# A change to a kernel

A Trainium2 kernel in Tile. Each change is traced through the code before it is run; then its result is given, and at the end why.

## The inputs

From the reference program:

~~~python
D_MODEL = 1024
BATCH = 1
SEQ = 256
DEPTH = 1
MEM_LEN = 256
EPS = 1e-6
S5_WIDTH = 512
S5_GROUP = 16
S5_GROUPS = S5_WIDTH // S5_GROUP
S5_STATE = 64
SGU_WIDTH = 1024
SGU_HEADS = 8
SGU_HEAD_DIM = SGU_WIDTH // SGU_HEADS
CHUNK = 128
XATTN_HEADS = 4
XATTN_HEAD_DIM = D_MODEL // XATTN_HEADS
D_FF = ((8 * D_MODEL // 3 + 255) // 256) * 256
OFF_U = S5_WIDTH
OFF_V = OFF_U + SGU_WIDTH
OFF_GA = OFF_V + SGU_WIDTH
OFF_GB = OFF_GA + D_MODEL
IN_COLS = OFF_GB + D_MODEL
DEPTH_2 = 2
GRID_W = 64
CTX_LEN = 256
HEAD_DIM = 64
BRANCH_WIDTH = D_MODEL // 2
FOURIER_GROUP_DIM = 64
FOURIER_GROUPS = BRANCH_WIDTH // FOURIER_GROUP_DIM
CONV_WIDTH = BRANCH_WIDTH
CONV_KERNEL = 31
GQA_Q_HEADS = BRANCH_WIDTH // HEAD_DIM
GQA_GROUP = 4
GQA_KV_HEADS = GQA_Q_HEADS // GQA_GROUP
DIFF_QK_DIM = HEAD_DIM
DIFF_V_DIM = 2 * HEAD_DIM
DIFF_HEADS = BRANCH_WIDTH // DIFF_V_DIM
N_BRANCH = 4
FFN_HIDDEN = -(-8 * D_MODEL // (3 * 256)) * 256
ROPE_BASE = 10000.0
Q_BLOCK = 128
LN_EPS = 1e-5
def setup_inputs(seed=0):
    out = dict(first_inputs(seed))
    for name, value in second_inputs(seed + 1).items():
        if name != "x":
            out[name + "_2"] = value
    return out
def setup_inputs(seed=0):
    import zlib
    import numpy as np
    out = dict(_drawn_inputs(seed))
    spreads = {}
    factors = {'mix_norm_g': 4.762,
     's5_lam_re': 8.0,
     's5_lam_im': 3.506,
     's5_log_step': 3.547,
     's5_b_re': 4.925,
     's5_b_im': 4.935,
     's5_c_re': 4.946,
     's5_c_im': 4.872,
     'sgu_ln_g': 8.0,
     'sgu_ln_b': 8.0,
     'sgu_bias': 7.574,
     'xattn_norm_g': 8.0,
     'mem_norm_g': 8.0,
     'ffn_norm_g': 3.892,
     'norm_mix_2': 8.0,
     'conv_b_2': 8.0,
     'conv_ln_g_2': 8.0,
     'conv_ln_b_2': 8.0,
     'q_norm_2': 8.0,
     'k_norm_2': 8.0,
     'lam_q1_2': 4.222,
     'lam_k1_2': 3.076,
     'lam_q2_2': 3.802,
     'lam_k2_2': 5.47,
     'diff_norm_2': 8.0,
     'norm_ffn_2': 6.851,
     'final_norm_2': 2.904}
    for name, (base, spread) in spreads.items():
        noise = np.random.default_rng([zlib.crc32(name.encode()), seed]).standard_normal(out[name].shape)
        drawn = base * np.exp(spread * noise) if base else spread * noise
        out[name] = __import__('jax').numpy.asarray(drawn.astype(out[name].dtype))
    for name, factor in factors.items():
        out[name] = (out[name] * factor).astype(out[name].dtype)
    return out
~~~

## The kernel

This version passes the check below. Parts that the changes do not touch are left out, as marked.

~~~python
import math
from contextlib import ExitStack
import numpy as np
import concourse.bass as bass
import concourse.tile as tile
from concourse import mybir
from concourse._compat import with_exitstack
F32 = mybir.dt.float32
F32R = mybir.dt.float32r
I32 = mybir.dt.int32
AF = mybir.ActivationFunctionType
ALU = mybir.AluOpType
ADD, SUB, MUL, MAX = ALU.add, ALU.subtract, ALU.mult, ALU.max
# ... lines 14 to 23 left out
WMAX = 1024
# ... lines 25 to 101 left out
def _prep(a):
# ... lines 103 to 133 left out
    for l in range(2):
# ... lines 135 to 142 left out
        o[f"ada{l}"] = np.ascontiguousarray(a["w_ada_2"][l].T)
# ... lines 144 to 150 left out
class Prog:
    def __init__(self, ctx, tc, t, voff, dbg):
        self.ctx, self.tc, self.nc, self.t, self.voff, self.dbg = ctx, tc, tc.nc, t, voff, dbg
        pool = lambda name, bufs, **k: ctx.enter_context(tc.tile_pool(name=name, bufs=bufs, **k))
# ... lines 155 to 162 left out
        self.due, self.mod, self.chain = 0, {}, None
# ... lines 164 to 171 left out
    def extra(self, es, pages):
        self.pxp = es.enter_context(self.tc.tile_pool(name="more", bufs=pages))
    def res(self, name, dt=F32):
        return self.rp.tile([128, PAGE], dt, tag="res", bufs=2, name=name)
# ... lines 176 to 179 left out
        return self.pgp.tile([128, PAGE], dt, tag="pg", name=name)
# ... lines 181 to 186 left out
    def t512(self, name, dt=F32, tag="n"):
        return self.tp.tile([128, 512], dt, tag=tag, bufs=self.NT[tag], name=name)
# ... lines 189 to 191 left out
    def ps(self, name, tag="pm"):
        return self.pp.tile([128, 512], F32, tag=tag, bufs=self.NP[tag], name=name)
# ... lines 194 to 203 left out
    def ts(self, out, a, s1, s2, op0, op1=None):
        if op1 is None:
# ... lines 206 to 211 left out
    def wload(self, src, kc, full=False):
        nc = self.nc
        n = src.shape[-1]
        if full:
            w = self.load(self.wp.tile([128, WMAX], F32, tag="wl", name="wf", bufs=3)[:, :n], src)
            return w.rearrange("p (k n) -> p k n", k=kc)
        raw = self.wp.tile([128, WMAX], F32, tag="wr", name="wr", bufs=3)[:, :n]
        nc.sync.dma_start(out=raw, in_=src)
        hi = self.wp.tile([128, WMAX], F32R, tag="wh", name="wh", bufs=3)[:, :n]
        lo = self.wp.tile([128, WMAX], F32R, tag="wl", name="wl", bufs=3)[:, :n]
        nc.scalar.copy(hi, raw)
        self.tt(lo, raw, hi.bitcast(F32), SUB)
# ... lines 224 to 233 left out
    def proj_fm(self, parts, rhs, n_tok, evac, blocks=None, tiles=None, groups=None, full=False, first=None):
        nt = parts[0][0].shape[3] // parts[0][1] // 128
        ks = [(p, b, k) for p, (src, kc) in enumerate(parts) for b in range(src.shape[1]) for k in range(kc)]
        whole = groups is None
        if whole:
            per = 512 // n_tok
            if tiles is None:
                tiles = [(c, j) for c in (range(parts[0][0].shape[0]) if blocks is None else blocks) for j in range(nt)]
            groups = [[(c, j, 0, n_tok) for c, j in tiles[i:i + per]] for i in range(0, len(tiles), per)]
        use = {}
        for gi, grp in enumerate(groups):
            for x in grp:
                use[x[0]] = gi
        w = {} if first is None else {(0, 0, 0): first}
        for gi, grp in enumerate(groups):
# ... lines 249 to 251 left out
            for jj, (c, j, _, _) in enumerate(grp):
                s = slice(j * 128, j * 128 + 128)
                for ki, (p, b, k) in enumerate(ks):
# ... lines 255 to 270 left out
    def proj_wide(self, parts, rhs, evac, blocks=None):
        nc = self.nc
        nt = parts[0][0].shape[3] // parts[0][1] // 128
        for c in range(parts[0][0].shape[0]) if blocks is None else blocks:
# ... lines 275 to 277 left out
            for j in range(nt):
# ... lines 279 to 281 left out
                for k, (h, l) in enumerate(ks):
# ... lines 283 to 306 left out
    def rsqrt(self, x, n, eps, chained=False):
# ... lines 308 to 314 left out
        for _ in range(3):
# ... lines 316 to 321 left out
    def ssq_add(self, st, hv, g=None):
# ... lines 323 to 325 left out
        def square(out):
            if g is None:
# ... lines 328 to 332 left out
        if w == 256:
            q = self.tp.tile([128, 256], F32, tag="q", bufs=2, name="q")
# ... lines 335 to 356 left out
    def means(self, st, parts):
        st["ps"] = st["share"]["ps"] if st["share"] else self.ps("ss", st["tag"])
        c = st["col"]
        for tt in range(2):
            for j, a in enumerate(parts):
# ... lines 362 to 366 left out
    def bcast_rows(self, cols, out=None):
        nc = self.nc
        if out is None:
# ... lines 370 to 374 left out
    def norm_apply(self, hk, rb, g, hi, lo, shift=None):
# ... lines 376 to 379 left out
        if shift is None:
# ... lines 381 to 385 left out
    def norm256(self, h, g, name, st, page=None, rb=None):
        if rb is None:
# ... lines 388 to 417 left out
    def sincos(self, x, n):
        tl = lambda nm: self.sp.tile([128, 64], F32, tag="sm", name=nm)[:, :n]
        k, r, u, s, c = tl("sk"), tl("sr"), tl("su"), tl("ss"), tl("sc")
# ... lines 421 to 436 left out
        for _ in range(2):
# ... lines 438 to 461 left out
    def s5_tables(self):
# ... lines 463 to 496 left out
        B = [s5.tile([128, 32, 16], F32, name=f"B{i}") for i in range(2)]
# ... lines 498 to 500 left out
        tmp = [self.t512("bt", F32, "e").rearrange("p (g c) -> p g c", g=32) for _ in range(4)]
        kb = [x.unsqueeze(2).broadcast_to([128, 32, 16]) for x in (kr, ki)]
        bb = [self.bc[i].rearrange("p (g c) -> p g c", g=32) for i in range(2)]
        self.cmul(B, bb, kb, tmp)
        wide = lambda nm: self.t512(nm, F32, "e")
        for (o0, a0, n, b0) in ((2, 1, 1, 1), (3, 1, 2, 2), (5, 1, 4, 4)):
            tmp = [wide("qt")[:, :n * 32].rearrange("p (k g) -> p k g", k=n) for _ in range(4)]
# ... lines 508 to 522 left out
        for _ in range(3):
# ... lines 524 to 537 left out
        for m in (1, 2, 4, 8, 16):
            bb = [x.unsqueeze(2).broadcast_to([128, 32, m]) for x in (ec, es)]
            A = [E[i][:, :, 0:m] for i in range(2)]
            tmp = [wide("rt")[:, :m * 32].rearrange("p (g k) -> p g k", k=m) for _ in range(4)]
            self.cmul([E[i][:, :, m:2 * m] for i in range(2)], A, bb, tmp)
# ... lines 543 to 552 left out
    def s5_F(self, gq):
        nc = self.nc
        F = [self.s5b.tile([128, 4, 9, 16], F32, tag="F", bufs=4, name=f"F{i}") for i in range(2)]
# ... lines 556 to 562 left out
        t1, t3 = [self.t512("ft", F32, "h").rearrange("p (g t c) -> p g t c", g=4, t=8) for _ in range(2)]
# ... lines 564 to 596 left out
    def s5_E(self, gq):
# ... lines 598 to 600 left out
        bb = [self.B[i][:, g].unsqueeze(2).broadcast_to(sh) for i in range(2)]
        pb = [self.PE[i][:, g].unsqueeze(3).broadcast_to(sh) for i in range(2)]
        v4 = lambda x: x.rearrange("p (g t c) -> p g t c", g=4, t=8)
        t1, t3 = [v4(self.s5b.tile([128, 512], F32, tag="et", name="et")) for _ in range(2)]
        E = [self.t512("E", F32, "e") for i in range(2)]
        self.tt(t1, bb[1], pb[1], MUL, nc.gpsimd)
        self.tt(t3, bb[1], pb[0], MUL, nc.gpsimd)
        self.tt(v4(E[0]), bb[0], pb[0], MUL)
        self.tt(v4(E[1]), bb[0], pb[1], MUL)
# ... lines 610 to 620 left out
    def s5_states(self, xa2):
# ... lines 622 to 646 left out
        for hf in range(2):
            V = self.pp.tile([128, 2, 512], F32, tag="sc", bufs=1, name="V")
# ... lines 649 to 667 left out
            if X is None:
# ... lines 669 to 687 left out
            for i, op in ((0, SUB), (1, ADD)):
                a, b = [v3(self.s5b.tile([128, 512], F32, tag="et", name="mt")) for _ in range(2)]
# ... lines 690 to 771 left out
        wh, wl = [x[:, 0] for x in self.wload(self.t["sgu_w"], 1)]
# ... lines 773 to 799 left out
    def first_mixer(self, h, x, room):
        nc, t = self.nc, self.t
        with ExitStack() as es:
            self.sp = es.enter_context(self.tc.tile_pool(name="small", bufs=16))
            self.s5 = es.enter_context(self.tc.tile_pool(name="s5", bufs=1))
            self.s5b = es.enter_context(self.tc.tile_pool(name="s5b", bufs=2))
            self.s5a = es.enter_context(self.tc.tile_pool(name="s5a", bufs=1))
# ... lines 807 to 825 left out
            rbs = self.tp.tile([128, 256], F32, tag="q", bufs=2, name="rbs")
# ... lines 827 to 873 left out
            _run(self.proj_fm([(t["w_xa"], 8)], full, 256, ev_xa, full=True, first=w0))
            self.bc = []
            bc = self.res("bc")
            for i, n in enumerate(("s5_bre", "s5_bim", "s5_cre", "s5_cim")):
# ... lines 878 to 883 left out
            _weave((st, 6, 18), (c, 1, 6))
            _weave((st, 1), (lags, 1, 6), (c, 1, 4))
            _weave((lags, 1), (c, 1, 8))
        room()
        _weave((out, 1, 9), (c, 1, 9))
        _run(out)
        _run(c)
    def first_merge(self, h, mn):
# ... lines 892 to 899 left out
        _run(self.proj_fm([(t["w_pa"], 4)], self.k256(self.ya), 256, ev_pa))
        mn = mn()
        st = self.stats()
        _run(self.proj_fm([(t["w_out"], 8)], self.k256((mh, ml)), 256, self.ev_add(h, 0.5, st), groups=self.tail(256)))
        return st, mn
    def ev_add(self, h, scale, st, also=None):
        def ev(n0, cnt, pv, t0=0):
# ... lines 907 to 909 left out
            if also is not None:
# ... lines 911 to 916 left out
    def xattn(self, h, st, mn, later):
# ... lines 918 to 929 left out
        _run(self.proj_fm([(t["w_k"], 8)], self.k256(mn), 256, ev_to(kp)))
        hn = self.norm256(h, self.v("xat_g"), "hx", st, rb=rb)
        lhs = lambda k, tt: tuple(mn[i][:, k * 256 + tt * 128:k * 256 + tt * 128 + 128] for i in range(2))
        _run(self.proj_tm(t["w_v"], 4, lhs, (0, 1), ev_v))
# ... lines 934 to 954 left out
        for i, _ in enumerate(self.proj_fm([(t["w_q"], 8)], self.k256(hn), 256, ev_to(qp))):
            self.fill(2)
            if i:
                next(hg)
        _run(hg)
        st = self.stats()
        _run(self.proj_fm([(t["w_xo"], 8)], self.k256(op), 256, self.ev_add(h, 1.0, st), groups=self.tail(256)))
        return st
    def scores(self, pair, nk, scale, turns=True):
        nc = self.nc
        ps = self.pp.tile([128, 2, 512], F32, tag="sc", bufs=1, name="sc")[:, :, :nk]
        n = len(pair[0][1])
        todo = [[(x, ps[:, x], q[i][a], k[i][b], i == a == b == 0, i == n - 1 and a == 1)
                 for i in range(n) for a, b in ((0, 0), (0, 1), (1, 0))] for x, (q, k) in enumerate(pair)]
# ... lines 969 to 973 left out
        es = [self.t512("e", F32, "e")[:, :nk] for _ in pair]
        for x, e in enumerate(es):
            nc.scalar.activation(e, ps[:, x], AF.Exp, bias=st[:, 2 + x:3 + x], scale=scale, accum_out=st[:, 4 + x:5 + x])
        nc.vector.reciprocal(st[:, 6:8], st[:, 4:6])
        return [(e, st[:, 6 + x:7 + x]) for x, e in enumerate(es)]
    def softmax(self, *args):
# ... lines 980 to 982 left out
        return [e for e, _ in out]
    def transposed(self, e, nkt, alloc):
# ... lines 985 to 987 left out
        for k0 in range(0, nkt, per):
            ps = self.ps("pT", "tr")
            for kk in range(per):
                for tt, x in enumerate(e):
# ... lines 992 to 997 left out
    def swiglu(self, gate, up, down, rhs, n_tok, pages, ev_down, thirds, lead=None, before_down=None):
# ... lines 999 to 1001 left out
        for ti, fs in enumerate(thirds):
# ... lines 1003 to 1006 left out
            def ev_g(n0, cnt, pv, t0=0, rb=None):
                if rb is not None:
# ... lines 1009 to 1015 left out
            def ev_u(n0, cnt, pv, t0=0, rb=None):
                v = gate_ps.pop((n0, t0))
                if rb is not None:
# ... lines 1019 to 1025 left out
            if ti == 0 and n_tok == 512:
                gu = [self.proj_fm([(w, 8)], rhs, n_tok, ev, groups=[[(0, 0, 0, 256)], [(0, 0, 256, 512)]])
                      for w, ev in ((gate, ev_g), (up, ev_u))]
                for _ in range(2):
                    for g in gu:
                        next(g)
                        yield
                _run(*gu)
                lo = 1
            for f in range(lo, len(fs), per):
                r, rb = lead if f == 0 and ti == 0 and lead else (rhs, None)
                blocks = fs[f:f + per]
                yield from self.proj_fm([(gate, 8)], r, n_tok, lambda *a: ev_g(*a, rb=rb), blocks=blocks)
                yield from self.proj_fm([(up, 8)], r, n_tok, lambda *a: ev_u(*a, rb=rb), blocks=blocks)
            r = lambda k: tuple(G[x][k // fpp][:, (k % fpp) * n_tok:(k % fpp + 1) * n_tok] for x in range(2))
            last = ti == len(thirds) - 1
            if last and before_down:
                before_down()
            yield from self.proj_fm(down(ti), r, n_tok, lambda *a: ev_down(ti, *a), groups=self.tail(n_tok) if last else None)
    def swiglu_wide(self, gate, up, down, rhs, page, ev_down, lead=None, before_down=None):
        nc = self.nc
        G = [page(i) for i in range(-(-NF // 4))]
        sums = {}
        def added(which, f, pv, rb):
            if f % 2 == 0:
                sums[which] = self.t512("sm", F32, "g")
            x = sums[which][:, f % 2 * 256:f % 2 * 256 + 256]
            nc.scalar.copy(x, pv[:, 1])
            self.tt(x, pv[:, 0], x, ADD)
            if rb is not None:
                self.tt(x, x, rb, MUL)
            return sums[which]
        def ev_g(f, pv, rb=None):
            x = added(0, f, pv, rb)
            if f % 2:
                th = self.t512("th", F32, "h")
                nc.scalar.activation(th, x, AF.Tanh, scale=0.5)
                self.stt(x, th, 1.0, x, ADD, MUL)
        def ev_u(f, pv, rb=None):
            x = added(1, f, pv, rb)
            if f % 2:
                self.tt(x, x, sums[0], MUL)
                g = G[f // 4].rearrange("p (f x n) -> p x f n", f=4, x=2)[:, :, f % 4 - 1:f % 4 + 1]
                self.split(x.rearrange("p (f n) -> p f n", f=2), g[:, 0], g[:, 1])
        for f in range(0, NF, 2):
            r, rb = lead if f == 0 and lead else (rhs, None)
            yield from self.proj_wide([(gate, 8)], r, lambda *a: ev_g(*a, rb=rb), [f, f + 1])
            yield from self.proj_wide([(up, 8)], r, lambda *a: ev_u(*a, rb=rb), [f, f + 1])
        if before_down:
            before_down()
        yield from self.proj_wide(down, lambda k: G[k // 4][:, k % 4 * 512:k % 4 * 512 + 512], ev_down)
    def hpair(self, name, page=None):
        x = [(page or self.page)(name, F32R) for _ in range(2)]
        at = lambda k: x[k // 4][:, k % 4 * 512:k % 4 * 512 + 512]
        return (lambda k: (at(k)[:, :256], at(k)[:, 256:])), at
    def ffn1(self, h, st, before_down):
        t = self.t
        g = self.v("ffn_g")
        nc = self.nc
        parts, raw = self.hpair("hr")
        for k in range(8):
            x, (hi, lo) = h[:, k * 256:k * 256 + 256], parts(k)
            nc.scalar.mul(hi, x, g[:, k:k + 1])
            self.stt(lo, x, g[:, k:k + 1], hi.bitcast(F32), MUL, SUB)
        rb = self.rs_bcast(st)
        parts, hn = self.hpair("hf")
        for k in range(8):
            self.norm_apply(h[:, k * 256:k * 256 + 256], rb, g[:, k:k + 1], *parts(k))
        self.hold()
        rbs = self.t512("rbs", F32, "n")[:, :256]
        nc.scalar.copy(rbs, rb)
        st = self.stats()
        st2 = self.stats(share=st)
        page = lambda i: (self.xpage if i < 4 else self.page)("G", F32R)
        self.run(self.swiglu_wide(t["w_gate"], t["w_up"], [(t["w_downa"], 8), (t["w_downb"], 6)], hn, page,
                                  self.ev_wide(h, 0.5, [(st, None), (st2, self.v("fin_g"))]), (raw, rbs), before_down), 0.25)
        return st
    def ev_wide(self, h, scale, sts):
        def ev(n, pv):
            s = slice(n * 256, n * 256 + 256)
            c = scale if isinstance(scale, float) else scale[:, n:n + 1]
            for x in range(2):
                self.stt(h[:, s], pv[:, x], c, h[:, s], MUL, ADD)
            if n % 2 or n >= 6:
                for st, g in sts:
# ... lines 1111 to 1120 stand in the diff
            self.due -= 1
            with self.tc.issue_after(self.chain) if self.chain else ExitStack():
                next(self.bg, None)
    def final(self, h, rb, g, out=None):
        for k in range(8):
            s = slice(k * 256, k * 256 + 256)
            self.stt(h[:, s], h[:, s], g[:, k:k + 1], rb, MUL, MUL)
            if out is not None and k % 2:
                s = slice((k - 1) * 256, (k + 1) * 256)
                self.nc.sync.dma_start(out=out[:, s], in_=h[:, s])
    def ada_pool(self, es):
        nc = self.nc
        self.ap = es.enter_context(self.tc.tile_pool(name="ada", bufs=1))
        self.sc = []
        for i in range(2):
            x = self.ap.tile([128, 1024], F32, name=f"silu{i}")
            nc.sync.dma_start(out=x, in_=self.t["c2"][i].partition_broadcast(128))
            for s in (slice(0, 512), slice(512, 1024)):
                th = self.ap.tile([128, 512], F32, tag="aj", bufs=1, name="aj")
                nc.scalar.activation(th, x[:, s], AF.Tanh, scale=0.5)
                self.stt(th, th, 1.0, x[:, s], ADD, MUL)
                self.ts(x[:, s], th, 0.5, None, MUL)
            self.sc.append(x)
# ... lines 1144 to 1159 stand in the diff
            m = self.cp.tile([128, 8], F32, name=f"mod{l}_{what}_{s}")
            self.tt(m, raw[i][:, 0], raw[i][:, 1], ADD)
            self.modulation(l, what, s, m, m)
    def ada_tiles(self, es, n, bufs):
        self.awn = n
        self.awp = es.enter_context(self.tc.tile_pool(name="adaw", bufs=bufs))
    def modulation(self, l, what, s, m, x):
        self.tt(m, x, self.v(f"bada{l}")[:, what * 8:what * 8 + 8], ADD)
        if what in (1, 4):
            g = self.v(f"nmix{l}" if what == 1 else f"nffn{l}")
            self.stt(m, m, 1.0, g, ADD, MUL)
        elif what in (2, 5):
            self.ts(m, m, 0.5, None, MUL)
        self.mod[l, what, s] = m
    def hpages(self, n_tok):
        kpp = PAGE // n_tok
        H = [[self.page("H", F32R) for _ in range(8 // kpp)] for _ in range(2)]
        return lambda k, a, b: tuple(H[x][k // kpp][:, (k % kpp) * n_tok + a:(k % kpp) * n_tok + b] for x in range(2))
    def norm_mod(self, l, what, i, h, rb, at, g=None):
        g = self.mod[l, what + 1, i] if g is None else g
        for k in range(8):
            hi, lo = at(k, i * 256, i * 256 + 256)
            self.norm_apply(h[:, k * 256:k * 256 + 256], rb, g[:, k:k + 1], hi, lo, self.mod[l, what, i][:, k:k + 1])
    def rope(self, x, n_x, out):
        nc = self.nc
        sw = self.ps("sw", "st")[:, :n_x]
        nc.tensor.matmul(sw, lhsT=self.swap, rhs=x[:, :n_x], start=True, stop=True)
        b = self.t512("rb", F32, "h")[:, :n_x]
        self.tt(b, sw, self.rot2[:, 256:512], MUL)
        self.tt(x[:, :n_x], x[:, :n_x], self.rot2[:, 0:256], MUL)
        self.tt(x[:, :n_x], x[:, :n_x], b, ADD)
        self.split(x, out[0], out[1])
    def head_norm(self, l, zs, gs, outs):
        nc = self.nc
        n = [z.shape[1] // 128 for z in zs]
        ps = self.ps("hs", "st")
        col = 0
        for z in zs:
            sq = self.t512("hq", F32, "h")[:, :z.shape[1]]
            nc.scalar.square(sq, z)
            for tt in range(z.shape[1] // 128):
                nc.tensor.matmul(ps[:, col:col + 2], lhsT=sq[:, tt * 128:tt * 128 + 128], rhs=self.bd64,
                                 start=True, stop=True)
                col += 2
        rs = self.rsqrt(ps[:, :col], col, EPS)
        col = 0
        for z, g, out in zip(zs, gs, outs):
            w = z.shape[1]
            rb = self.ps("hb", "tr")
            r = self.t512("hr", F32, "h")
            n = w // 64
            nc.vector.tensor_copy(r[:, :w].rearrange("p (j d) -> p j d", j=n), rs[:, col:col + n].unsqueeze(2).broadcast_to([128, n, 64]))
            for tt in range(w // 128):
                c = slice(tt * 128, tt * 128 + 128)
                nc.tensor.transpose(rb[:, c], r[:, c], self.ident)
                col += 2
            x = self.t512("hx", F32, "h")[:, :w]
            self.stt(x, z, g, rb[:, :w], MUL, MUL)
            self.rope(x, 256, out)
    def values(self, l, at, n):
        nc = self.nc
        vz = self.t512("vz", F32, "g")
        _run(self.proj_fm([(self.t[f"zv{l}"], 8)], lambda k: at(k, 0, 512), 512,
                          lambda n0, cnt, pv: nc.scalar.copy(vz, pv[:, 0]), blocks=[n]))
        ps = self.ps("vT", "tr")
        for tt in range(4):
            c = slice(tt * 128, tt * 128 + 128)
            nc.tensor.transpose(ps[:, c], vz[:, c], self.ident)
        v = [self.kvp.tile([128, 512], F32R, tag="v" + x, bufs=2, name="v" + x) for x in "hl"]
        self.split(ps, *v)
        return v
    def zproj(self, src, block, at, n, kind):
        nc = self.nc
        z = self.t512("z", F32, "g")
        hi, lo = [self.kvp.tile([128, 512], F32R, tag=kind + x, bufs=2, name=kind + x) for x in "hl"]
        _run(self.proj_fm([(src, 8)], lambda k: at(k, 0, n), n,
                          lambda n0, cnt, pv: nc.scalar.copy(z[:, :n], pv[:, 0]), blocks=[block]))
        return z[:, :n], (hi[:, :n], lo[:, :n])
    @staticmethod
    def halved(q, k, c, keys):
        half = lambda x, j, c: [tuple(y[64 * j:64 * j + 64, c] for y in x)]
# ... lines 1241 to 1244 left out
    def gqa(self, l, at, qs, branch):
        nc, t = self.nc, self.t
        nq = 256 * len(qs)
        kz, kp = self.zproj(t[f"zk{l}"], 0, at, 512, "k")
        self.head_norm(l, [kz], [self.v(f"kg{l}")], [kp])
        gv = self.values(l, at, 0)
        for n in range(4):
            z, q = self.zproj(t[f"zq{l}"], n, at, nq, "q")
            self.head_norm(l, [z], [self.v(f"qg{l}")], [q])
            yield
            for i in qs:
                keys = slice(0, 512) if i == 0 else slice(256, 512)
                nk = keys.stop - keys.start
                ops = self.ps("o", "o")
                ov = ops.rearrange("p (j n) -> p j n", j=2)
                es = [self.softmax(self.halved(q, kp, c, keys), nk, 0.125) for c in self.tts(i)]
                for j in range(2):
                    pt = self.transposed([e[j] for e in es], nk // 128, self.pt512)
                    for m in range(nk // 128):
                        kt = keys.start // 128 + m
                        self.mm3(ov[:, j], tuple(x[:, kt * 128:kt * 128 + 128] for x in gv),
                                 pt[m], m == 0, m == nk // 128 - 1)
                    yield
                c = slice(n * nq + i * 256, n * nq + i * 256 + 256)
                for j in range(2):
                    rows = slice(64 * j, 64 * j + 64)
                    self.split(ov[rows, j], branch[0][rows, c], branch[1][rows, c])
    def diff(self, l, at, qs, branch):
        nc, t = self.nc, self.t
        nq = 256 * len(qs)
        for n in range(4):
            zq, dq = self.zproj(t[f"zd{l}"], 2 * n, at, nq, "q")
            zk, dk = self.zproj(t[f"zd{l}"], 2 * n + 1, at, 512, "k")
            self.rope(zq, 256, dq)
            self.rope(zk, 256, dk)
            dv = self.values(l, at, 1 + n)
            yield
            for i in qs:
                keys = slice(0, 512) if i == 0 else slice(256, 512)
                nk = keys.stop - keys.start
                es = [self.scores(self.halved(dq, dk, c, keys), nk, 0.125) for c in self.tts(i)]
                for (e0, r0), (e1, r1) in es:
                    self.ts(e1, e1, r1, self.nlam[l], MUL, MUL)
                    self.stt(e0, e0, r0, e1, MUL, ADD)
                pt = self.transposed([e[0][0] for e in es], nk // 128, self.pt512)
                ops = self.ps("od", "o")[:, :256]
                for m in range(nk // 128):
                    kt = keys.start // 128 + m
                    self.mm3(ops, tuple(x[:, kt * 128:kt * 128 + 128] for x in dv),
                             pt[m], m == 0, m == nk // 128 - 1)
                o = self.t512("od", F32, "h")
                nc.scalar.copy(o[:, :256], ops)
                nc.scalar.square(o[:, 256:], ops)
                ps = self.ps("ds", "st")
                for tt in range(2):
                    nc.tensor.matmul(ps[:, tt:tt + 1], lhsT=o[:, 256 + tt * 128:384 + tt * 128], rhs=self.one128,
                                     start=True, stop=True)
                rs = self.rsqrt(ps[:, :2], 2, EPS)
                rb = self.bcast_rows(rs[:, :2])
                c = slice(n * nq + i * 256, n * nq + i * 256 + 256)
                x = self.t512("dx", F32, "h")[:, :256]
                self.stt(x, o[:, :256], self.dg[l], rb, MUL, MUL)
                self.split(x, branch[0][:, c], branch[1][:, c])
                yield
# ... lines 1309 to 1312 left out
    def fourier(self, qs, branch):
        nc, t, Z = self.nc, self.t, self.Z
        nq = 256 * len(qs)
# ... lines 1316 to 1319 left out
        for i in qs:
            for c0 in (0, 2):
# ... lines 1322 to 1337 left out
                self.split(o, *[x[:, :4 * nq].rearrange("p (c n) -> p c n", c=4)[:, c0:c0 + 2, i * 256:i * 256 + 256] for x in branch])
                yield
    def conv_in(self, l, at, qs):
        nc = self.nc
        nq = 256 * len(qs)
        ns = len(qs)
# ... lines 1344 to 1347 left out
        def ev(n0, cnt, pv):
# ... lines 1349 to 1358 left out
            th = self.t512("cth", F32, "g")[:, :nq].rearrange("p (s n) -> p s n", s=ns)
            nc.scalar.activation(th, g, AF.Tanh, scale=0.5)
            self.stt(uv, th, 1.0, a, ADD, MUL)
        yield from self.proj_fm([(self.t[f"zc{l}"], 8)], lambda k: at(k, 0, nq), nq, ev)
    def conv(self, l, qs, branch):
        nc = self.nc
        ns = len(qs)
        nq = 256 * ns
        cw = self.v(f"cw{l}")
        for c in range(4):
            u = self.U[:, c, 0:ns]
            y = self.cvp.tile([128, 512], F32, tag="cy", bufs=1, name="cy")[:, :nq].rearrange("p (s n) -> p s n", s=ns)
# ... lines 1371 to 1383 left out
        mb = ps[:, :nq]
        for c in range(4):
            nc.tensor.matmul(mb.rearrange("p (s n) -> p s n", s=ns), lhsT=self.one512.broadcast_to([128, 128]), rhs=yf(c), start=c == 0, stop=c == 3)
        acc = self.cvp.tile([128, 512], F32, tag="cy", bufs=1, name="cacc")[:, :nq]
        sv = lambda x: x.rearrange("p (s n) -> p s n", s=ns)
        for c in range(4):
            self.tt(yf(c), yf(c), sv(mb), SUB)
            if c == 0:
                nc.scalar.square(sv(acc), yf(c))
            else:
                q = self.t512("cq")[:, :nq]
                nc.scalar.square(sv(q), yf(c))
                self.tt(acc, acc, q, ADD)
        yield
        ps = self.ps("cv", "st")
        for tt in range(ntt):
            nc.tensor.matmul(ps[:, tt:tt + 1], lhsT=acc[:, tt * 128:tt * 128 + 128], rhs=self.one512, start=True, stop=True)
        rs = self.rsqrt(ps[:, :ntt], ntt, LN_EPS)
        rb = self.bcast_rows(rs)
        for c in range(4):
            self.stt(yf(c), yf(c), self.v(f"clg{l}")[:, c:c + 1], sv(rb), MUL, MUL)
            yield
        branch = self.oc = branch()
        for c in range(4):
            x, th = self.t512("cx")[:, :nq], self.t512("ct")[:, :nq]
            b, hb = self.v(f"clb{l}")[:, c:c + 1], self.hclb[l][:, c:c + 1]
            nc.scalar.activation(sv(th), yf(c), AF.Tanh, bias=hb, scale=0.5)
            nc.scalar.activation(sv(x), yf(c), AF.Identity, bias=b)
            self.stt(x, th, 1.0, x, ADD, MUL)
            s = slice(c * nq, c * nq + nq)
            nc.scalar.mul(branch[0][:, s], x, 0.5)
            self.stt(branch[1][:, s], x, 0.5, branch[0][:, s].bitcast(F32), MUL, SUB)
            yield
    def merge(self, l, b, at, nq, branch, M, first, last):
        nc, t = self.nc, self.t
        per = 512 // nq
        tpp = PAGE // nq
        gts = {}
        def ev_g(n0, cnt, pv):
            g = self.gtp.tile([128, 512], F32, tag="gt", name="gt")
            nc.scalar.activation(g, pv.rearrange("p j n -> p (j n)"), AF.Tanh, scale=0.5)
            gts[n0 % 8] = g
        def ev_b(n0, cnt, pv):
            m = M[0][n0 // tpp][:, (n0 % tpp) * nq:(n0 % tpp + cnt) * nq]
            g = gts.pop(n0)
            p = pv.rearrange("p j n -> p (j n)")
            if first:
                self.stt(m, g, 1.0, p, ADD, MUL)
                return
            self.stt(g, g, 1.0, p, ADD, MUL)
            if not last:
                self.tt(m, m, g, ADD)
            else:
                self.tt(g, m, g, ADD)
                if n0 % tpp == 0:
                    M[1].append((self.page("Mh", F32R), self.page("Ml", F32R)))
                self.split(g, *[x[:, (n0 % tpp) * nq:(n0 % tpp + cnt) * nq] for x in M[1][-1]])
        rb = lambda k: tuple(x[:, k * nq:k * nq + nq] for x in branch)
        for n in range(0, 8, per):
            blocks = list(range(b * 8 + n, b * 8 + n + per))
            yield from self.proj_fm([(t[f"zg{l}"], 8)], lambda k: at(k, 0, nq), nq, ev_g, blocks=blocks)
            yield from self.proj_fm([(t[f"wb{l}"][b], 4)], rb, nq, ev_b,
                                    tiles=[((n + j) // 2, (n + j) % 2) for j in range(per)])
    def mixer(self, l, hs, at, spill, then=None):
        nc, t = self.nc, self.t
        qs = [0] if l == 1 else [0, 1]
        nq = 256 * len(qs)
        with ExitStack() as es:
            new = lambda name, bufs: es.enter_context(self.tc.tile_pool(name=name, bufs=bufs))
            self.kvp, self.cvp, self.gtp, self.ptp = new("kv", 1), new("cv", 1), new("gt", 2), new("pt", 4)
            if l == 0:
                self.ada_tiles(es, 512, 1)
            br = lambda n: (self.page(n + "_hi", F32R), self.page(n + "_lo", F32R)) if nq == 512 else self.halves(n, F32R)
            brr = lambda n: (self.res(n + "_hi", F32R), self.res(n + "_lo", F32R))
            if l == 1:
                _run(self.conv_in(l, at, qs))
                self.Z = self.page("Zh", F32R), self.page("Zl", F32R)
            _run(self.fourier_in(l, at, (0, 1)))
            if l == 0:
                then()
                _run(self.conv_in(l, at, qs))
            of = brr("of")
            _run(self.fourier(qs, of))
# ... lines 1467 to 1480 stand in the diff
            rm = lambda k: tuple(x[:, (k % tpp) * nq:(k % tpp + 1) * nq] for x in M[1][k // tpp])
            sts = [self.stats(("st", "tr")[i]) for i in qs]
            _run(self.proj_fm([(t[f"wo{l}"], 8)], rm, nq, self.ev_res(l, 2, hs, qs, sts), groups=self.tail(nq)))
        return hs, sts
    def ffn2(self, l, hs, sts):
        t = self.t
        last = l == 1
        qs = [0] if last else [0, 1]
        if last:
            parts, both = self.hpair("H")
            self.norm_mod(l, 3, 0, hs[0], self.rs_bcast(sts[0]), lambda k, *_: parts(k))
            st = self.stats()
            _run(self.swiglu_wide(t[f"w1{l}"], t[f"w3{l}"], [(t[f"w2{l}a"], 8), (t[f"w2{l}b"], 6)], both,
                                  lambda i: self.page("G", F32R), self.ev_wide(hs[0], self.mod[l, 5, 0], [(st, None)])))
            return hs, [st]
        nq = 256 * len(qs)
        with ExitStack() as es:
            self.extra(es, 4)
            self.ada_tiles(es, 1024, 2)
            self.bg = _seq(self.ada(0, 5, [0, 1]), *[self.ada(1, x, [0, 1] if x < 2 else [0]) for x in range(6)])
            at = self.hpages(nq)
            for i in qs:
                rb = self.rs_bcast(sts[i])
                self.norm_mod(l, 3, i, hs[i], rb, at)
                self.hold()
            sts = [self.stats(("st", "tr")[i]) for i in qs]
            thirds = [list(range(8)), list(range(8, 16)), list(range(16, 22))]
            ev = self.ev_res(l, 5, hs, qs, sts)
            ev0 = self.ev_res(l, 5, hs, qs, None)
            pages = lambda ti, x, n: [(self.xpage if ti == 1 else self.page)("G", F32R) for i in range(n)]
            down = lambda ti: [(t[f"w2{l}a"][:, ti:ti + 1], 8)] if ti < 2 else [(t[f"w2{l}b"], 6)]
            self.run(self.swiglu(t[f"w1{l}"], t[f"w3{l}"], down, lambda k: at(k, 0, nq), nq, pages,
                                 lambda ti, *a: (ev if ti == len(thirds) - 1 else ev0)(*a), thirds), 0.8)
            _run(self.bg)
        return hs, sts
    def ev_res(self, l, what, hs, qs, sts):
        def ev(n0, cnt, pv, t0=0):
            for j in range(cnt):
                n = n0 + j
                s = slice(n * 256, n * 256 + 256)
                for x in range(pv.shape[2] // 256):
                    i = t0 // 256 + x
                    self.stt(hs[i][:, s], pv[:, j, x * 256:x * 256 + 256], self.mod[l, what, i][:, n:n + 1],
                             hs[i][:, s], MUL, ADD)
                    if sts is not None and (n % 2 or n >= 6):
                        self.ssq_add(sts[i], hs[i][:, (n if n >= 6 else n - 1) * 256:(n + 1) * 256])
        return ev
    def second_start(self):
        nc, t = self.nc, self.t
        ld = lambda n, w: self.cp.tile([128, w], F32, name=n)
        self.swap, self.rot2, self.bd64 = ld("swap", 128), ld("rope", 512), ld("bd64", 2)
        for n, x in (("swap", self.swap), ("rope", self.rot2), ("bd64", self.bd64)):
            nc.sync.dma_start(out=x, in_=t[n])
        self.one128, self.one512 = ld("one128", 1), ld("one512", 1)
        nc.vector.memset(self.one128, 1.0 / 128)
        nc.vector.memset(self.one512, 1.0 / 512)
        lam = self.t512("lam")
        nc.sync.dma_start(out=lam, in_=t["lam"][0].partition_broadcast(128))
        d = self.sp.tile([128, 64], F32, tag="sm", name="ld")[:, :4]
        for l in range(2):
            for j in range(2):
                o = l * 256 + j * 128
                junk = self.sp.tile([128, 64], F32, tag="sm", name="lj")
                nc.vector.scalar_tensor_tensor(junk, lam[:, o:o + 64], 1.0, lam[:, o + 64:o + 128], MUL, MUL,
                                               accum_out=d[:, 2 * l + j:2 * l + j + 1])
        e = self.cexp(d, 4)
        self.nlam, self.dg, self.hclb = [], [], []
        for l in range(2):
            li = 0.8 - 0.6 * math.exp(-0.3 * l)
            x, g, hb = ld(f"nlam{l}", 1), ld(f"dgs{l}", 1), ld(f"hclb{l}", 4)
            self.tt(x, e[:, 2 * l + 1:2 * l + 2], e[:, 2 * l:2 * l + 1], SUB)
            self.ts(x, x, -li, None, ADD)
            self.ts(g, self.v(f"dg{l}"), 1.0 - li, None, MUL)
            self.ts(hb, self.v(f"clb{l}"), 0.5, None, MUL)
            self.nlam.append(x)
            self.dg.append(g)
            self.hclb.append(hb)
def _run(*gens):
    for g in gens:
        for _ in g:
            pass
def _seq(*gens):
    for g in gens:
        yield from g
def _weave(*gens):
    _run(_woven(*gens))
def _woven(*gens):
    live = [[g, n, (m or [1 << 30])[0]] for g, n, *m in gens]
    while live:
        for x in list(live):
            for _ in range(x[1]):
                x[2] -= 1
                if x[2] < 0 or next(x[0], live) is live:
                    live.remove(x)
                    break
                yield
@with_exitstack
def kernel_body(ctx, tc, t, voff, out, dbg=None):
    p = Prog(ctx, tc, t, voff, dbg)
    flat = lambda x: x.rearrange("p k n -> p (k n)")
    h = p.res("hx")
    with ExitStack() as ea:
        with ExitStack() as es:
            mn = []
            def room():
                p.ada_pool(ea)
# ... lines 1587 to 1593 stand in the diff
            p.sp = es.enter_context(tc.tile_pool(name="small2", bufs=8))
            at = [None]
            hc = p.load(p.res("hc"), flat(t["ctx_2"]))
            rbc = p.sp.tile([128, 256], F32, name="rbc", bufs=1)
            tc.nc.scalar.copy(rbc, p.rs_bcast(p.ssq(hc, "tr")))
            st = p.xattn(h, st, mn, p.second_start)
            def context():
                _run(p.bg)
                at[0] = p.hpages(512)
                p.norm_mod(0, 0, 1, hc, rbc, at[0])
            st = p.ffn1(h, st, context)
            at = at[0]
            rs = p.rsqrt(st["ps"][:, :4], 4, EPS, True)
            g = p.tiny.tile([128, 40], F32, tag="tiny", name="g2")[:, :8]
            p.tt(g, p.mod[0, 1, 0], p.v("fin_g"), MUL)
            p.norm_mod(0, 0, 0, h, p.bcast_rows(rs[:, 2:4], st["ps"][:, 256:]), at, g)
            p.Z = p.page("Zh", F32R), p.page("Zl", F32R)
            _run(p.fourier_in(0, at, (2, 3)))
        HD = p.dr.tile([2, 128, PAGE], F32, name="HD")
        def first_out():
# ... lines 1614 to 1620 stand in the diff
    p.dump("l0c", hs[1])
    at = p.hpages(512)
    for i in range(2):
        p.norm_mod(1, 0, i, hs[i], p.rs_bcast(sts[i]), at)
    tc.nc.sync.dma_start(out=HD[1], in_=hs[0])
    hs, sts = p.mixer(1, hs, at, [HD[1]])
    hs, sts = p.ffn2(1, hs, sts)
    p.final(hs[0], p.rs_bcast(sts[0]), p.v("fin2_g"), out)
def kernel(**inputs):
    import concourse.bacc as _bacc
    from concourse.bass_utils import run_bass_kernel_spmd as _run_spmd
    arrays = _prep(inputs)
    voff, _ = _vec_layout(inputs)
    nc = _bacc.Bacc("TRN2", target_bir_lowering=False, num_devices=1)
    aps = {n: nc.dram_tensor(n, v.shape, mybir.dt.from_np(v.dtype), kind="ExternalInput").ap()
           for n, v in arrays.items()}
    out = nc.dram_tensor("out", (128, PAGE), F32, kind="ExternalOutput").ap()
    with tile.TileContext(nc) as tc:
        kernel_body(tc, aps, voff, out)
    r = _run_spmd(nc, [arrays], core_ids=[0])
    o = r.results[0]["out"]
    return np.ascontiguousarray(o.reshape(128, 8, T).transpose(2, 1, 0)).reshape(1, T, D)
~~~

## The check

Each version is built for the chip and then run in the instruction-level simulator with its race detector on. The run must end, and the outputs must be finite and agree with the reference within bounds. A version can fail by a data race, a semaphore race, a deadlock, NaN or inf, wrong values, a read of memory that it has not written, or a refusal by the build. The simulator fills memory that was never written with NaN and refuses most reads of bytes that still belong to an earlier tile. Tile gives a tile its slot at its first write; tiles of one tag take their slots in the order in which the code first writes them, while other ready work may be reordered; a deadlock over slots is found when the kernel is built.

## Change 1, to the kernel above

~~~diff
--- before.py
+++ after.py
@@ -1111,10 +1111,25 @@
                     self.ssq_add(st, h[:, (n if n >= 6 else n - 1) * 256:(n + 1) * 256], g)
         return ev
     def hold(self):
-        self.chain = [i for i in self.nc.cur_bb.bb.instructions if i.engine == mybir.EngineType.DVE][-1]
+        self.chain = self.newest()
+    def newest(self):
+        return next(i for i in reversed(self.nc.cur_bb.bb.instructions) if i.engine == mybir.EngineType.DVE)
+    def paced(self, gen, steps):
+        before = self.newest()
+        while True:
+            now = self.newest()
+            with self.tc.issue_after(before):
+                for _ in range(steps):
+                    if next(gen, gen) is gen:
+                        return
+            before = now
+            yield
     def run(self, gen, rate):
+        _run(self.filled(gen, rate))
+    def filled(self, gen, rate):
         for _ in gen:
             self.fill(rate)
+            yield
     def fill(self, rate):
         self.due += rate
         while self.due >= 1:
@@ -1144,16 +1159,20 @@
     def ada(self, l, what, streams):
         nc = self.nc
         raw = [self.ap.tile([128, 2, 8], F32, tag="ar", bufs=4, name="ar") for _ in streams]
+        if self.awn > 512:
+            nc.vector.memset(raw[-1][:, 1], 0.0)
         for j in range(8):
             r = (what * 8 + j) * 128
             n = self.awn
             for b in range(0, 1024, n):
                 w = self.awp.tile([128, n], F32, tag="aw", name="aw")
                 nc.sync.dma_start(out=w, in_=self.t[f"ada{l}"][r:r + 128, b:b + n])
-                for c in range(0, n, 512):
-                    for i, s in enumerate(streams):
-                        junk = self.ap.tile([128, 512], F32, tag="aj", bufs=1, name="aj")
-                        nc.vector.scalar_tensor_tensor(junk, w[:, c:c + 512], 1.0, self.sc[s][:, b + c:b + c + 512], MUL, MUL,
+                for i, s in enumerate(streams):
+                    m = n if i == len(streams) - 1 else 512
+                    for c in range(0, n, m):
+                        x = w[:, c:c + m]
+                        junk = x if i == len(streams) - 1 else self.ap.tile([128, 512], F32, tag="aj", bufs=1, name="aj")
+                        nc.vector.scalar_tensor_tensor(junk, x, 1.0, self.sc[s][:, b + c:b + c + m], MUL, MUL,
                                                        accum_out=raw[i][:, (b + c) // 512, j:j + 1])
                 yield
         for i, s in enumerate(streams):
@@ -1467,14 +1486,15 @@
             M = [[self.page("M") for _ in range(nq // 256)]]
             og = br("og")
             cg = self.conv(l, qs, lambda: br("oc"))
-            _weave((self.gqa(l, at, qs, og), (3, 2)[l]), (self.merge(l, 0, at, nq, of, M, True, False), (1, 2)[l]), (cg, 8, 37))
+            _weave((self.gqa(l, at, qs, og), (3, 2)[l]), (self.merge(l, 0, at, nq, of, M, True, False), (1, 2)[l]),
+                   (self.paced(cg, 3), 1, 6))
+            od = brr("od")
+            _weave((self.diff(l, at, qs, od), (2, 2)[l]), (self.merge(l, 2, at, nq, og, M, False, False), (3, 3)[l]),
+                   (self.paced(cg, (4, 6)[l]), 1))
             self.hold()
-            od = brr("od")
-            _weave((self.diff(l, at, qs, od), (3, 4)[l]), (self.merge(l, 2, at, nq, og, M, False, False), (7, 6)[l]), (cg, 5, 5))
-            _run(cg)
-            self.run(self.merge(l, 1, at, nq, self.oc, M, False, False), 1.5)
+            self.run(self.merge(l, 1, at, nq, self.oc, M, False, False), 1.2)
             M.append([])
-            self.run(self.merge(l, 3, at, nq, od, M, False, True), 1)
+            self.run(self.merge(l, 3, at, nq, od, M, False, True), 1.2)
             _run(self.bg)
             hs = [self.load(self.res(f"h{i}"), spill[i]) for i in qs]
             tpp = PAGE // nq
@@ -1587,7 +1607,7 @@
                 p.extra(es, 4)
                 p.ada_tiles(es, 1024, 2)
                 mn.append(p.memory())
-                p.bg = _seq(p.ada(0, 1, [0, 1]), p.ada(0, 0, [0, 1]))
+                p.bg = _seq(*[p.ada(0, x, [0, 1]) for x in (1, 0, 2)])
             p.first_mixer(h, flat(t["x"]), room)
             p.hold()
             st, mn = p.first_merge(h, mn[0])
@@ -1614,7 +1634,7 @@
             p.final(h, p.bcast_rows(rs[:, :2], p.ps("rb", "tr")), p.v("fin_g"))
             p.dump("first", h)
             tc.nc.sync.dma_start(out=HD[0], in_=h)
-        p.bg = _seq(p.ada(0, 2, [0, 1]), p.ada(0, 4, [0, 1]), p.ada(0, 3, [0, 1]))
+        p.bg = _seq(p.ada(0, 4, [0, 1]), p.ada(0, 3, [0, 1]))
         hs, sts = p.mixer(0, [h, hc], at, [HD[0], flat(t["ctx_2"])], first_out)
         hs, sts = p.ffn2(0, hs, sts)
     p.dump("l0x", hs[0])
~~~

### Trace

**1. Hunks in order.**
- `hold`, `newest`, `paced`, `run`, `filled`: `hold` takes the last DVE instruction through a reversed search. `paced` wraps a generator so that its DVE instructions follow an older DVE instruction. `run` now goes through `filled`.
- `ada`: `raw[-1][:, 1]` is set to zero when `awn > 512`. The last stream uses one instruction of `m = n` columns and writes its junk over `w`. Touches tags `ar`, `aw`, `aj`.
- `mixer`: new rates for the weaves, `conv` goes through `paced`, `_run(cg)` is gone, `hold` moves below the second weave, and the fill rates change.
- `room`: `ada(0, 2, ...)` joins the first background sequence.
- `kernel_body`: `ada(0, 2, ...)` leaves the sequence before `mixer(0)`.

**2. `ada` with `awn = 1024`, two streams.** `b` takes only 0. For i=0, m=512 and c=0, 512, so `raw[0][:, 0, j]` and `raw[0][:, 1, j]` are written. For i=1, m=1024 and c=0, so only `raw[1][:, 0, j]` is written, for j=0..7. Does `self.tt(m, raw[i][:, 0], raw[i][:, 1], ADD)` read unwritten bytes? Column 1 of `raw[1]` comes from `nc.vector.memset(raw[-1][:, 1], 0.0)`, shape [128, 8]. With one stream, `raw[-1]` is `raw[0]`, and i=0 is also the last, so the zeroed tile is the one summed whole. Each byte read has a writer.

**3. `ada` with `awn = 512`.** `b` takes 0 and 512, and m=512 for both streams. The index `(b + c) // 512` is 0, then 1, so both columns are written without a memset.

**4. Can one `ada` start at 512 and continue at 1024?** That would leave column 1 without its zeros, since the test stands at the generator's start and `n = self.awn` is read in the loop. The first sequence is built after `p.ada_tiles(es, 1024, 2)` and drained by `_run(p.bg)` in `context`. The second is assigned just before `mixer(0)`, which sets 512 at its top and drains it with `_run(self.bg)`. `ffn2` sets 1024 before it builds its own sequence and drains that before its pool closes. No generator crosses a change of width.

**5. The in-place junk.** Does writing `x = w[:, c:c + m]` destroy data needed later? The stream loop is now outermost, and only the last stream overwrites `w`. At i=0 both halves have been read into `aj`; at i=1 the instruction reads and writes identical addresses. The Trainium skill's page on VectorE warns of overlap when a single source uses both read ports. This instruction has two tensor inputs, so the second port carries `self.sc[s]`, and the overlap is exact rather than partial. `sc[s]` is [128, 1024] and the slice 0:1024 fits. All operands are fp32 SBUF tiles of 128 partitions starting at partition 0. The next DMA into that slot is ordered behind the last accessor by Tile.

**6. Tag `ar`.** With `awn = 1024` and two streams, `raw[1]` is now first written before `raw[0]`. Each `ada` uses at most two of four slots, and the sums at its end release them, so two consecutive calls fit.

**7. Moved `ada(0, 2)`.** Who reads `mod[0, 2, i]`? `ev_res(l, 2, ...)` in `mixer(0)`, and `context` has finished the first sequence by then. The tile lies in `cp`, under the same name. The first sequence grows from 16 to 24 yields; `context` runs whatever the fills leave.

**8. Does `conv` finish, and is `self.oc` set in time?** `_woven` decrements `x[2]` and drops the first `paced` after 6 calls, which is 18 conv steps. Its suspension point is the `yield` outside the `with`, so closing it leaves no open block, and `cg` itself is still held by `mixer`. The second `paced` has no limit, and `_woven` loops `while live`, so it ends only when `next(gen, gen) is gen` returns. Hence `cg` is exhausted before `self.merge(l, 1, at, nq, self.oc, ...)`, which covers the removed `_run(cg)`.

**9. Does the new order close a cycle over slots?** In round r, `before` is the newest DVE instruction at the start of round r-1, since `now` is taken before the steps of that round. In the first round of each `paced`, both are taken there. The added edges therefore always point backwards in program order. One way to close a cycle is a conv tile first written in round r-2 or earlier, in a tag another generator must obtain before the start of round r-1, whose release waits for round r.

**10. Conv tiles that live over yields.** `y` and `cacc` use tag `cy` in `cvp`, which only conv names in the printed lines. `cq`, `cx`, `ct` are made and consumed inside one step. `rb` from `bcast_rows` lives over the first three yields of the `clg` loop, and other generators may ask for PSUM in between. The printed tail has 1 + 4 + 4 yields; the old limit 37 suggests the `clg` loop ends at step 37, with `rb` made at step 34. For l=0, rounds of 4 after 18 are 19-22, 23-26, 27-30, 31-34, 35-38: `rb` crosses one boundary. Its readers wait for an instruction before step 31, earlier than `rb`. For l=1, rounds of 6 are 31-36 and 37-42: again one boundary.

**11. If those counts are off by a few.** The four uses of `rb` span at most four consecutive steps. With 4 or 6 steps per round, four consecutive steps touch at most two rounds, so no reader lies two rounds later. If `diff` wants the same tag meanwhile, its tile waits for in-place `self.stt(yf(c), ...)` instructions that need no slot of `diff`. This closes for any offset in the second weave. In the first weave, six rounds of 3 cover steps 1-18. The lines of the tap loop are left out; the printed `y` is in a private tag.

**12. Pages and `res`.** `oc` is obtained at about step 38, now some rounds into the second weave where the old code took it in the first round; both are after `merge(l, 0)`. `od = brr("od")` still follows the weave that ends the reads of `of`, so the two `res` slots are free for it. No page is held by more owners than before.

**13. `merge` and `diff` at new rates.** `gts` passes from `ev_g` to `ev_b` inside one `merge`, and the four merges of a layer do not overlap. `diff` writes `od`, read only by the later `merge(l, 3, ...)`. The second weave ends when both and `conv` are done.

**14. `hold` and `newest`.** Both filter on the DVE engine; by this point DVE instructions exist in the block, and `issue_after` already took such an object in `fill`. `filled` keeps one fill per item, and `_run` drains it. The rates 1.2 only move the background work, which `_run(self.bg)` completes.

**15. Weighing.** The riskiest new access is the sum over `raw[-1][:, 1]`, closed by the memset together with `self.awn` being fixed for each sequence. The next is the ordering added by `paced`, closed by `before = now`, which lags one whole round. What remains open is the left-out tap loop and the slot counts. No fault is met in the printed lines, so the forecast is that the version passes.

Verdict before the run: it passes the check (chance of passing: 85 in 100).

### Result

The version passed the check. It also gave the right result on a Trainium2 chip.

## Why change 1 passed

A near version deadlocked:

~~~text
DeadlockException: Deadlock detected!
Tile Mh_10867 (needed by I-10869, InstTensorCopy from kernel.py::210) is waiting for a slot of tag 'pg' of pool 'pages' (bufs=8); all of that tag's slots are held by H_5609, H_5610, H_5611, H_5612, M_6950, M_6951, oc_hi_10360, oc_lo_10361.
Tile gt_10970 (needed by I-10971, InstActivation from kernel.py::1443) is waiting for a slot of tag 'gt' (without tag= or offset=, a tile's tag is its name) of pool 'gt' (bufs=2); all of that tag's slots are held by gt_10840, gt_10906.
[cut]
~~~

From that version to this one:

~~~diff
--- before.py
+++ after.py
@@ -1160,4 +1160,6 @@
         nc = self.nc
         raw = [self.ap.tile([128, 2, 8], F32, tag="ar", bufs=4, name="ar") for _ in streams]
+        if self.awn > 512:
+            nc.vector.memset(raw[-1][:, 1], 0.0)
         for j in range(8):
             r = (what * 8 + j) * 128
@@ -1170,9 +1172,7 @@
                     for c in range(0, n, m):
                         x = w[:, c:c + m]
-                        junk = x if m == n else self.ap.tile([128, 512], F32, tag="aj", bufs=1, name="aj")
+                        junk = x if i == len(streams) - 1 else self.ap.tile([128, 512], F32, tag="aj", bufs=1, name="aj")
                         nc.vector.scalar_tensor_tensor(junk, x, 1.0, self.sc[s][:, b + c:b + c + m], MUL, MUL,
                                                        accum_out=raw[i][:, (b + c) // 512, j:j + 1])
-                    if m > 512:
-                        nc.vector.memset(raw[i][:, 1, j:j + 1], 0.0)
                 yield
         for i, s in enumerate(streams):
@@ -1491,9 +1491,9 @@
             od = brr("od")
             _weave((self.diff(l, at, qs, od), (2, 2)[l]), (self.merge(l, 2, at, nq, og, M, False, False), (3, 3)[l]),
-                   (self.paced(cg, 3), 1, 5))
+                   (self.paced(cg, (4, 6)[l]), 1))
             self.hold()
-            _weave((self.filled(self.merge(l, 3, at, nq, od, M, False, False), 1.2), 1), (self.paced(cg, 2), 1))
+            self.run(self.merge(l, 1, at, nq, self.oc, M, False, False), 1.2)
             M.append([])
-            self.run(self.merge(l, 1, at, nq, self.oc, M, False, True), 1.2)
+            self.run(self.merge(l, 3, at, nq, od, M, False, True), 1.2)
             _run(self.bg)
             hs = [self.load(self.res(f"h{i}"), spill[i]) for i in qs]
~~~

The place most easily broken is tag `pg` in layer 0, with 8 slots. Only a `merge` with `last` true makes `Mh` and `Ml` pages. At nq = 512, `br` puts `oc` in two pages, while `brr` puts `od` in `res`.

The near version ran `merge(l, 1, ..., self.oc, M, False, True)` last. Its message shows all eight slots held: four `H`, two `M`, `oc_hi` and `oc_lo`. `Mh_10867` therefore waits. `oc` is still to be read by later tiles of that merge, and the gates of those tiles wait too: `gt_10970` finds both `gt` slots held by `gt_10840` and `gt_10906`. Likely `gt_10840` is the one waiting for its split into `Mh_10867`.

This version runs `merge(l, 1, ..., self.oc, M, False, False)` first, so the two `oc` pages are released, then `merge(l, 3, ..., od, M, False, True)`, whose branch holds no page. The first `Mh` and `Ml` take the two freed slots. The kernel before the change had the same order, so the change keeps this protection and, for these two merges, alters the fill rates and moves `hold` to just before them. The second pair also needs pages; part of `page` is left out, so the pass shows that it fits, not the printed count. The rule comes from the code and the message. The near version gave no program, so nothing of it reached a chip.

The trace in hindsight. Step 12 came nearest, but "No page is held by more owners than before" was asserted without adding up the eight `pg` slots. The step did place `od` in the `res` slots, but drew nothing from it about which branch may be merged last, so the merge order was never named as what decides the case. 

Step 10 rested on left-out lines and a guess: "the old limit 37 suggests" where the `clg` loop ends. Step 11 made its conclusion independent of that offset. Steps 2 to 4, on the zeroed column, hold on recount.

The pass settles step 15's open doubt about slot counts and the left-out tap loop for this build.

To carry over. When merges that share a page pool are reordered or re-paced, add up the slots held when the last merge first writes its output pages, and check whether that merge's own input still holds slots of the same tag.
